# A change to a kernel

A Trainium2 kernel in raw Bass. Each change is traced through the code before it is run; then its result is given, and at the end why.

## The inputs

From the reference program:

~~~python
D_MODEL = 1024
BATCH = 1
SEQ = 1024
DEPTH = 2
GRID_W = 64
CTX_LEN = 256
N_GROUPS = 4
GROUP_W = D_MODEL // N_GROUPS
MIX_W = N_GROUPS * GROUP_W
N_H = 4
HEAD_DIM = GROUP_W // N_H
ROT_DIM = HEAD_DIM // 2
ROPE_THETA = 10000.0
Q_BLOCK = 128
DIFF_QK = HEAD_DIM // 2
MLA_Q_RANK = D_MODEL // 4
MLA_KV_RANK = D_MODEL // 8
MLA_NOPE = HEAD_DIM
MLA_ROPE = ROT_DIM
GLA_DK = HEAD_DIM // 2
GLA_GATE_RANK = 16
GLA_GATE_NORM = 16.0
RET_DK = HEAD_DIM // 2
CHUNK = 64
FFN_HIDDEN = -(-8 * D_MODEL // (3 * 256)) * 256
RMS_EPS = 1e-6
IN_SIZES = (
    N_H * 2 * DIFF_QK, N_H * 2 * DIFF_QK, N_H * HEAD_DIM,
    MLA_Q_RANK, MLA_KV_RANK, MLA_ROPE,
    N_H * GLA_DK, N_H * GLA_DK, N_H * HEAD_DIM, N_H * HEAD_DIM,
    GLA_GATE_RANK, GLA_GATE_RANK,
    N_H * RET_DK, N_H * RET_DK, N_H * HEAD_DIM, N_H * HEAD_DIM,
)
IN_WIDTH = sum(IN_SIZES)
IN_SPLITS = tuple(int(s) for s in np.cumsum(IN_SIZES)[:-1])
kernel_name = 'hybrid_parallel_group_dit_trunk'
def setup_inputs(seed: int = 0) -> dict:
    key = jax.random.key(seed)
    ks = jax.random.split(key, 22)
    def nrm(k, shape, s):
        return jax.random.normal(k, shape, jnp.float32) * s
    eps = 2.0 ** (-5.0 - np.arange(N_H))
    ret_logit = jnp.asarray(np.log((1.0 - eps) / eps).astype(np.float32))
    return {
        'x': nrm(ks[0], (BATCH, SEQ, D_MODEL), 1.0),
        'c': nrm(ks[1], (BATCH, D_MODEL), 1.0),
        'ctx': nrm(ks[2], (BATCH, CTX_LEN, D_MODEL), 1.0),
        'c_ctx': nrm(ks[3], (D_MODEL,), 1.0),
        'ada_w': nrm(ks[4], (DEPTH, D_MODEL, 6 * D_MODEL), 0.5 * D_MODEL ** -0.5),
        'ada_b': nrm(ks[5], (DEPTH, 6 * D_MODEL), 0.02),
        'norm_g': 1.0 + nrm(ks[6], (DEPTH, 4, D_MODEL), 0.02),
        'w_in': nrm(ks[7], (DEPTH, D_MODEL, IN_WIDTH), D_MODEL ** -0.5),
        'diff_lam': nrm(ks[8], (DEPTH, 4, DIFF_QK), 0.1),
        'diff_norm': 1.0 + nrm(ks[9], (DEPTH, HEAD_DIM), 0.02),
        'mla_q_norm': 1.0 + nrm(ks[10], (DEPTH, MLA_Q_RANK), 0.02),
        'mla_kv_norm': 1.0 + nrm(ks[11], (DEPTH, MLA_KV_RANK), 0.02),
        'mla_w_uq': nrm(ks[12], (DEPTH, MLA_Q_RANK, N_H * (MLA_NOPE + MLA_ROPE)), MLA_Q_RANK ** -0.5),
        'mla_w_ukv': nrm(ks[13], (DEPTH, MLA_KV_RANK, N_H * (MLA_NOPE + HEAD_DIM)), MLA_KV_RANK ** -0.5),
        'gla_w_gate': nrm(ks[14], (DEPTH, 2, GLA_GATE_RANK, N_H * GLA_DK), GLA_GATE_RANK ** -0.5),
        'gla_b_gate': nrm(ks[15], (DEPTH, 2, N_H * GLA_DK), 0.1),
        'gla_norm': 1.0 + nrm(ks[16], (DEPTH, HEAD_DIM), 0.02),
        'ret_decay': ret_logit + nrm(ks[17], (DEPTH, 2, N_H), 0.01),
        'ret_norm': 1.0 + nrm(ks[18], (DEPTH, HEAD_DIM), 0.02),
        'w_out': nrm(ks[19], (DEPTH, MIX_W, D_MODEL), MIX_W ** -0.5),
        'ffn_w_in': nrm(ks[20], (DEPTH, D_MODEL, 2 * FFN_HIDDEN), D_MODEL ** -0.5),
        'ffn_w_out': nrm(ks[21], (DEPTH, FFN_HIDDEN, D_MODEL), FFN_HIDDEN ** -0.5),
    }
def setup_inputs(seed=0):
    import zlib
    import numpy as np
    out = dict(_drawn_inputs(seed))
    spreads = {}
    factors = {'diff_lam': 5.914,
     'diff_norm': 8.0,
     'mla_q_norm': 8.0,
     'mla_kv_norm': 8.0,
     'gla_b_gate': 5.286,
     'gla_norm': 8.0,
     'ret_norm': 8.0}
    for name, (base, spread) in spreads.items():
        noise = np.random.default_rng([zlib.crc32(name.encode()), seed]).standard_normal(out[name].shape)
        drawn = base * np.exp(spread * noise) if base else spread * noise
        out[name] = jnp.asarray(drawn.astype(out[name].dtype))
    for name, factor in factors.items():
        out[name] = (out[name] * factor).astype(out[name].dtype)
    return out
~~~

## The kernel

This version passes the check below. Parts that the changes do not touch are left out, as marked.

~~~python
from contextlib import ExitStack
import concourse.bass as bass
from concourse import mybir
F32 = mybir.dt.float32
F32R = mybir.dt.float32r
ALU = mybir.AluOpType
ACT = mybir.ActivationFunctionType
AX = mybir.AxisListType
P = 128
BANK = 512
D = 1024
KD = D // P
CTX, LAT = 256, 1024
N = CTX + LAT
NT = N // P
CT = CTX // P
DEPTH = 2
NH = 4
HD = 64
DK = 32
# ... lines 21 to 44 left out
OUTS = 2 * NH
R_H = 0
R_A = KD * N
R_QKD = R_A
R_GR = R_QKD + 4 * N
R_QM = R_GR + 4 * N
R_KM = R_QM + 4 * N
R_VM = R_KM + 4 * N
R_VD = R_VM + NT * 256
R_GZ = R_VD + NT * 256
# ... lines 55 to 66 left out
def build(nc, t):
    ctx = ExitStack()
    with ctx:
        def sb(name, shape):
            return ctx.enter_context(nc.sbuf_tensor(name, shape, F32))
        made = {}
        def sem(name):
            if name not in made:
                made[name] = ctx.enter_context(nc.semaphore(name))
            return made[name]
        proj = nc.dram_tensor("proj", [N, IN_W], F32).ap()
        att = nc.dram_tensor("att", [N, 512], F32).ap()
        scans = nc.dram_tensor("scans", [N, 512], F32).ap()
# ... lines 80 to 83 left out
        def region(start, *dims, parts=P, dtype=F32):
            size = 1
            for d in dims:
                size *= d
            assert start + size <= ARENA
            key = (start, size, dtype is F32R)
            if key not in placed:
                name = f"{'part' if dtype is F32R else 'region'}_{start}_{size}"
                placed[key] = nc.alloc_sbuf_tensor_at(name, [P, size], dtype, offset=arena_at + 4 * start)
            a = placed[key][0:parts, :]
            if len(dims) == 2:
                a = a.rearrange("p (a b) -> p a b", a=dims[0])
            if len(dims) == 3:
                a = a.rearrange("p (a b c) -> p a b c", a=dims[0], b=dims[1])
            if len(dims) == 4:
                a = a.rearrange("p (a b c d) -> p a b c d", a=dims[0], b=dims[1], c=dims[2])
            return a
        def region_r(start, *dims):
            return region(start, *dims, dtype=F32R)
        psum = ctx.enter_context(nc.psum_tensor("psum", [P, 8 * BANK], F32))
        def bank(b, n=BANK, parts=P):
            return psum[0:parts, b * BANK:b * BANK + n]
        ident = sb("ident", [P, P])
# ... lines 107 to 110 left out
        heads = sb("heads", [P, NH])
# ... lines 112 to 164 left out
        for _n in NORMS:
# ... lines 166 to 170 left out
            _c += (_n["y"] is not None) + (_n["pre"] is not None)
# ... lines 172 to 175 left out
        def blocks(l):
            before = len(spans(0)) if l else 0
            return [(before + j, a, n) for j, (a, n) in enumerate(spans(first_token(l, True)))]
        def back(l, block=None):
            j = 0 if block is None else block[0] - (len(spans(0)) if l else 0) + 1
# ... lines 181 to 183 left out
            if block is None:
# ... lines 185 to 187 left out
        def unit_slots(w_at, block, size):
            second = w_at + 5 * size if block is None else H_HI + 2 * N if block[1] + block[2] == N else w_at
# ... lines 190 to 192 left out
        WF = [[W_AT + (3 * half + i) * KD * P for i in range(3)] for half in range(2)]
# ... lines 194 to 196 left out
        def take(*dims, parts=P):
            size = 1
            for d in dims:
                size *= d
            start = _at[0]
            _at[0] += -(-size // 8) * 8
            return region(start, *dims, parts=parts)
        T_IN = [region(R_H + s * IN_W, IN_W) for s in range(2)]
        T_RD, T_RM, T_RR = take(16, DK), [take(1, DK) for _ in range(2)], take(8, DK)
        T_S = [(take(n, DK), take(n, DK)) for n in (16, 1, 8, NH)]
        T_QN = [take(3, P) for _ in range(2)]
        T_QNT, T_GT = take(3, P), take(P, parts=2 * GR)
        T_G = [region(lam_at + 6 * DK + s * (2 * P + 2 * GR), 2 * P + 2 * GR) for s in range(2)]
        T_MQ, T_MK = take(NH, MQ), take(NH, MQ)
        def in_steps(eng, count, parts):
            lag = max(i for i, _ in parts)
            peeled = lag + lag % 2
            def step(t, s, known):
                for i, part in parts:
                    if known is None or 0 <= known - i < count:
                        part(t - i, (s - i) % 2)
            for t in range(peeled):
                step(t, t % 2, t)
            with eng.Fori(peeled // 2, count // 2) as u:
                for s in range(2):
                    step(2 * u + s, s, None)
            for t in range(count, count + lag):
                step(t, t % 2, t)
# ... lines 225 to 229 left out
        ORDER = list(range(CT - 1, -1, -1)) + list(range(NT - 1, CT - 1, -1))
        CHUNKS = list(range(CC - 1, -1, -1)) + list(range(NC - 1, CC - 1, -1))
        _at[0] = R_VD
        VR = [take(NH, HD) for _ in range(4)]
        QBD = [[take(NH, P)] for _ in range(2)]
        KDTR = [take(2, NH, DK) for _ in range(2)]
# ... lines 236 to 238 left out
        for _s in range(2):
            QBD[_s].append(take(NH, P))
        MB = [take(NH * P) for _ in range(2)]
        SBDG = [take(2, 2, NH, HD) for _ in range(2)]
        KDTG = [take(2, 2, P) for _ in range(2)]
        assert _at[0] <= R_B + 4 * N
        _at[0] = R_B + 4 * N
        SBDR = [take(2, NH, HD) for _ in range(2)]
        MF = [take(NH, P) for _ in range(2)]
        SO = [take(NH * HD) for _ in range(2)]
        RMASK, RTMP = take(NH, P), take(2, NH, P)
        QDR = [take(2, P) for _ in range(2)]
        ST_R = take(NT, 2, HD)
        edge = take(2 * P)
        assert _at[0] <= ARENA
        ST_G = region(R_GZ, NC, 2, HD)
        LOADS = 4 * NT
        _at[0] = R_H
        A_QM = take(NH, P, parts=MQ)
# ... lines 258 to 264 stand in the diff
        A_OUT = region(R_GZ + NH * N, NT, OUTS * HD)
        Q_AT = R_GZ + NH * N + NT * OUTS * HD
        Q_STACK = region_r(Q_AT, 2, NH, P)[0:STACK]
        Q_HI = Q_AT + 2 * NH * P
        assert Q_HI + 2 * N <= ARENA
        K_HI, K_LO = R_H, R_H + 2 * N
        assert _at[0] <= R_A
# ... lines 272 to 320 stand in the diff
            if l == 0:
                out.append(Att(0, CT, 0, CT, 0))
                steps = CT * OUTS
            out.append(Att(CT, NT - CT, NT if l else CT, NT, steps))
            return out
        _at[0] = R_A
        F_HM = [take(D) for _ in range(2)]
        F_G = [take(512) for _ in range(2)]
        F_SG = [take(512) for _ in range(2)]
        F_SQ, F_OUTG = take(D), take(D)
        F_SS, F_RS = take(16), [take(16) for _ in range(2)]
        ADA_ROWS0 = region(R_B, ADA_FIRST * P, parts=2)
        F_ADA = [take(ADA_T, KD, BANK) for _ in range(2)]
        F_ROWS = take(ADA_T * BANK, parts=2)
        def fin_loop(l):
            return (0, NT, 0) if l == 0 else (CT, NT - CT, NT // 2)
# ... lines 337 to 349 left out
        def _(sp):
            for dst, name in ((ident, "c_ident"), (rope, "c_rope"), (heads, "c_heads"), (steps, "c_steps"), (sil_in, "cond")):
# ... lines 352 to 378 left out
            def norm(i):
# ... lines 380 to 387 left out
                if n["y"] is not None:
                    last = n["pre"] is None
# ... lines 390 to 414 left out
            def scan(l):
                tiles = proj.rearrange("(t p) c -> p t c", p=P)
                outs = scans.rearrange("(t p) c -> p t c", p=P)
# ... lines 418 to 427 left out
                def store(m):
                    part, n = m // NT, m % NT
                    if part % 2:
# ... lines 431 to 433 left out
                        sp.dma_start(outs[:, ORDER[n], at:at + 256], SO[r % 2]).then_inc(sem(f"so_out{r % 2}"), 16)
# ... lines 435 to 438 left out
                for m in range(LOADS - 4, LOADS):
                    store(m)
                for r in range(2):
                    sp.wait_ge(sem(f"so_out{r}"), 16 * NT * (l + 1))
                handover("sp", sp)
            def stack(l):
                sp.dma_start(region(R_VD, NT, 256), proj.rearrange("(t p) c -> p t c", p=P)[:, :, COL["dv"]:COL["dv"] + 256]
                             ).then_inc(sem("vd_in"), 16)
                sp.wait_ge(sem("vd_in"), 16 * (l + 1))
                handover("sp", sp)
# ... lines 449 to 455 stand in the diff
                handover("sp", sp)
            def finish(l):
                c0, count, base = fin_loop(l)
                sp.dma_start(F_OUTG, t["out_g"][l].partition_broadcast(P)).then_inc(sem("outg_in"), 16)
                with sp.Fori(0, count // 2) as u:
                    for s in range(2):
                        sp.wait_ge(sem("fin_turned"), 2 * base + 2 * u + s + 1)
                        tok = c0 + 2 * u + s
                        def rows(a):
# ... lines 465 to 470 left out
            def project_back(l, block=None):
                per, kk, _, _, w_at, units, _, _, _ = back(l, block)
                w = t["w_out"] if block is None else t["ffn_out"]
                raw = unit_slots(w_at, block, kk * P)[0]
                alone = int(raw[0] == raw[1])
                with sp.Fori(0, KD // 2) as u:
                    for s in range(2):
                        for j in range(per):
                            slot = j if per == 2 else s
                            sp.wait_ge(sem("wb_ready"), units + per * (2 * u + s) + j + 1 + alone)
                            sp.dma_start(region(raw[slot], kk * P), w[l, 2 * u + s, :, j * kk * P:(j + 1) * kk * P]
                                         ).then_inc(sem(f"wb_in{slot}"), 16)
                handover("sp", sp)
            def hidden(l, block):
                with sp.Fori(0, KH) as u:
                    for half in range(2):
                        sp.wait_ge(sem(f"wf_ready{half}"), block[0] * KH + u + 1)
                        sp.dma_start(region(WF[half][0], KD * P), t["ffn_in"][l, u, half]
                                     ).then_inc(sem(f"wf_in{half}"), 16)
# ... lines 490 to 506 left out
        def _(pe):
            mm = nc.tensor.matmul
            def mm3(out, a, b, start, stop):
                mm(out, a[0], b[0], start=start, stop=False)
                mm(out, a[0], b[1], start=False, stop=False)
                return mm(out, a[1], b[0], start=False, stop=stop)
# ... lines 513 to 515 left out
            def modulation_rows(b, w):
                for k in range(KD):
                    last = mm(bank(b, parts=2), sil[:, 2 * k:2 * k + 2], w[:, k, :], start=(k == 0), stop=(k == KD - 1))
                return last
            def modulation_turn(b, rows, n_m):
                for m in range(n_m):
                    last = nc.tensor.transpose(bank(b)[:, 2 * m:2 * m + 2], rows[:, m * P:(m + 1) * P], ident[0:2, 0:2])
                return last
            def first_modulation():
                pe.wait_ge(sem("sil_ready"), 1)
                for c in range(ADA_FIRST // ADA_M):
                    pe.wait_ge(sem(f"ada0_in{c}"), 16)
                    modulation_rows(c, region(R_H + c * ADA_M * D, KD, BANK)).then_inc(sem("ada0_made"), 1)
# ... lines 529 to 531 left out
            def norm(i):
                n = NORMS[i]
                c0 = n["c0"]
                if n["y"] is not None:
                    for c, w in spans(c0):
                        last = mm(psum[:, c - c0:c - c0 + w], ones[:], region(SQ_SUM, N)[:, c:c + w], start=True, stop=True)
                    last.then_inc(sem("sq_read"), 1)
                if n["pre"] is not None:
                    if n["y"] is not None:
# ... lines 541 to 605 left out
            def scan(l):
# ... lines 607 to 609 left out
                def turn_keys(g, n):
# ... lines 611 to 613 left out
                    elif g:
                        pe.wait_ge(sem("scm_kept"), base + NT - 1 + n)
                    out = bank(at % 2)
                    if g:
                        pe.wait_ge(sem("keys_ready"), l + 1)
                        for d in range(2):
                            last = nc.tensor.transpose(out[:, d * P:(d + 1) * P], E[d][:, KDE, n * P:(n + 1) * P], ident[:])
                    else:
                        last = nc.tensor.transpose(out[:, 0:P], region(R_GR, 4, N)[:, 3, n * P:(n + 1) * P], ident[:])
                    last.then_inc(sem("kt_turned"), 1)
                def increments(g, n):
# ... lines 625 to 631 left out
                    for d in range(2):
                        out = bank(2 + 4 * d + at % 2)
                        for c in range(2 if g else 1):
                            col = c * HD
                            for h in range(NH):
                                keys = KDTG[n % 2][:, c, d, h * DK:(h + 1) * DK] if g else KDTR[n % 2][:, d, h, :]
                                last = mm(out[h * DK:(h + 1) * DK, col:col + HD], keys, VR[m % 4][:, h, :], start=True,
                                          stop=True, skip_group_check=True)
                    last.then_inc(sem("u_made"), 1)
                def scores(g, r):
                    at, tile = NT * g + r, ORDER[r]
                    pe.wait_ge(sem("qbd_ready"), base + at + 1)
                    if g and r == 0:
                        pe.wait_ge(sem("u_fwd"), base + 2 * NT)
                        pe.wait_ge(sem("u_bwd"), base + 2 * NT)
                    if at >= 2:
                        pe.wait_ge(sem("scm_kept"), base + at - 1)
                    for d in range(2 if g else 1):
                        keys = E[d][:, KS] if g else region(R_GR, 4, N)[:, 3]
                        last = mm(bank(2 * d + r % 2), keys[:, tile * P:(tile + 1) * P],
                                  QBD[r % 2][d].rearrange("p h i -> p (h i)"), start=True, stop=True)
                    last.then_inc(sem("sc_made"), 1)
                def outputs(g, r):
                    at, tile = NT * g + r, ORDER[r]
                    m = 2 * NT * g + NT + r
                    out = bank(4 + r % 2, BANK if g else NH * HD)
# ... lines 658 to 662 left out
                    for d in range(2):
# ... lines 664 to 666 left out
                        mm(out, q, state, start=(d == 0), stop=False, skip_group_check=True)
                    pe.wait_ge(sem("scm_joined" if g else "scm_kept"), (NT * l if g else base) + r + 1)
                    wait_values(m)
                    for h in range(NH):
                        v = VR[m % 4][:, h, :]
                        if g:
                            part, v = out.rearrange("p (c h e) -> p c h e", c=2, h=NH)[:, :, h, :], v.unsqueeze(1).to_broadcast([P, 2, HD])
                        else:
                            part = out[:, h * HD:(h + 1) * HD]
                        last = mm(part, MF[r % 2][:, h, :], v, start=False, stop=(h == NH - 1), skip_group_check=True)
                    last.then_inc(sem("so_made"), 1)
                for g in range(2):
                    for n in range(NT + 1):
                        if n < NT:
                            turn_keys(g, n)
                        if n:
                            increments(g, n - 1)
                    for r in range(NT + 1):
                        if r < NT:
                            scores(g, r)
                        if r:
                            outputs(g, r - 1)
# ... lines 689 to 695 stand in the diff
                        if m in (1, 7):
# ... lines 697 to 702 stand in the diff
                            c, j = (2 * h + r - 1) // NH, (2 * h + r - 1) % NH
                            q, k = Q_STACK[:, c, j, :], K_STACK[c][:, j, :]
                        for c, w in (spans(0) if a.nk == NT else [(0, CTX)]):
                            at = 3 * (m % 2) * BANK + c
                            last = mm(psum[:, at:at + w], q, k[:, c:c + w], start=True, stop=True)
                        last.then_inc(sem("scored"), 1)
                    def turn(i, q, p):
                        n = a.step(i, q, p)
                        h = q // 2
                        if p == 0 and q % 2 == 0:
                            pe.wait_ge(sem("exp_done"), a.maps(i, 3 * h) + 1)
                        if p == 0 and q % 2 == 1:
                            pe.wait_ge(sem("maps_joined"), a.heads(i, h) + 1)
                        if begun(n):
                            pe.wait_ge(sem("pt_kept"), n)
                        src = (A_PD if q % 2 else A_PM)[h % 2]
                        first, end = a.pieces[p]
                        for kt in range(first, end):
# ... lines 721 to 744 stand in the diff
            def finish(l):
                c0, count, base = fin_loop(l)
                def modulate(t, s):
                    pe.wait_ge(sem(f"ada_in{s}"), 8 * ADA_T * (t - s) + 16 * ADA_T)
                    pe.wait_ge(sem("rows_kept"), t + 1)
                    for j in range(ADA_T):
                        last = modulation_rows(4 + j, F_ADA[s][:, j])
                    last.then_inc(sem("rows_made"), 1)
                def turn_tile(t, s):
                    T = 2 * base + t
# ... lines 755 to 760 left out
                    for k in range(KD):
                        last = nc.tensor.transpose(bank(2 * s + k // 4)[:, (k % 4) * P:(k % 4 + 1) * P],
                                                   F_HM[s][:, k * P:(k + 1) * P], ident[:])
# ... lines 764 to 766 left out
                in_steps(pe, count, [(1, turn_tile)] + ([(0, modulate)] if l == 0 else []))
                handover("pe", pe)
            def project_back(l, block=None):
                per, kk, src_at, _, w_at, units, chunks, t0, n = back(l, block)
                src = [region_r(at, KD if per == 1 else KH, N if per == 1 else FFN_T) for at in src_at]
                pieces = spans(t0) if per == 1 else [(0, n)]
                first = t0 if per == 1 else 0
                _, hi, lo = unit_slots(w_at, block, kk * P)
                with pe.Fori(0, KD // 2) as u:
                    for s in range(2):
                        for j in range(per):
                            slot = j if per == 2 else s
                            w = [region_r(at, kk, P) for at in (hi[slot], lo[slot])]
                            pe.wait_ge(sem("wb_ready"), units + per * (2 * u + s) + j + 3)
                            if j == 0:
                                pe.wait_ge(sem("yb_kept"), chunks + 2 * u + s + 1)
                            for a, m in pieces:
                                out = psum[:, 3 * s * BANK + a - first:3 * s * BANK + a - first + m]
                                for k in range(kk):
                                    last = mm3(out, [x[:, k, :] for x in w], [x[:, j * kk + k, a:a + m] for x in src],
                                               start=(j == 0 and k == 0), stop=(j == per - 1 and k == kk - 1))
                            last.then_inc(sem("yb_made"), 1)
                handover("pe", pe)
            def hidden(l, block):
                index, t0, n = block
                h = [region_r(at, KD, N) for at in (H_HI, H_LO)]
                with pe.Fori(0, KH) as u:
                    for half in range(2):
                        w = [region_r(at, KD, P) for at in WF[half][1:]]
                        pe.wait_ge(sem(f"wf_ready{half}"), index * KH + u + 2)
                        pe.wait_ge(sem("up_done" if half else "silu_done"), index * KH + u + 1)
                        for k in range(KD):
                            last = mm3(bank(half, n), [x[:, k, :] for x in w], [x[:, k, t0:t0 + n] for x in h],
                                       start=(k == 0), stop=(k == KD - 1))
                        last.then_inc(sem("up_made" if half else "gate_made"), 1)
# ... lines 802 to 818 left out
        def _(act):
# ... lines 820 to 824 left out
            def first_modulation():
                for c in range(ADA_FIRST // ADA_M):
                    act.wait_ge(sem("ada0_made"), c + 1)
                    nc.scalar.copy(ADA_ROWS0[:, c * BANK:(c + 1) * BANK], bank(c, parts=2)
# ... lines 829 to 940 left out
            def scan(l):
# ... lines 942 to 975 left out
                def keep_keys(n):
# ... lines 977 to 982 left out
                    for c in range(2):
                        rows = slice(c * CH, (c + 1) * CH)
                        last = nc.scalar.copy(KDTG[n % 2][rows, c].rearrange("p d k -> p (d k)"),
                                              bank(at % 2, 2 * P)[rows, :])
                    last.then_inc(sem("kdt_made1"), 1)
                def keep_increments(g, n):
                    at = NT * g + n
                    act.wait_ge(sem("u_made"), base + at + 1)
                    if g == 0:
                        if n != CT:
                            nc.scalar.copy(ST_R[:, n - 1 if n else NT - 1, 1, :], bank(6 + at % 2, HD))
                    else:
                        u = bank(6 + at % 2, 2 * HD).rearrange("p (c e) -> p c e", c=2)
                        if n in (0, CT):
                            nc.scalar.copy(ST_G[:, 2 * n, 1, :], u[:, 1, :])
                            if n == 0:
                                nc.scalar.copy(ST_G[:, NC - 1, 1, :], u[:, 0, :])
                        else:
                            nc.scalar.copy(ST_G[:, 2 * n - 1:2 * n + 1, 1, :], u)
                    act.drain().then_inc(sem("u_bwd"), 1)
                def spread_states(g, r):
# ... lines 1004 to 1007 left out
                    elif g == 0:
                        act.wait_ge(sem("zeros_r_set"), l + 1)
                    for h in range(NH):
                        rows = slice(h * DK, (h + 1) * DK)
                        if g:
                            last = nc.scalar.copy(SBDG[r % 2][rows, :, :, h, :],
                                                  ST_G[rows, 2 * tile:2 * tile + 2].rearrange("p c d e -> p d c e"))
                        else:
                            last = nc.scalar.copy(SBDR[r % 2][rows, :, h, :], ST_R[rows, tile])
                    last.then_inc(sem("sbd_ready"), 1)
                def keep_outputs(g, r):
# ... lines 1019 to 1022 left out
                    for c in range(2 if g else 1):
                        rows = slice(c * CH, (c + 1) * CH) if g else slice(0, P)
                        last = nc.scalar.copy(SO[at % 2][rows, :], bank(4 + r % 2)[rows, c * 256:(c + 1) * 256])
# ... lines 1026 to 1049 left out
            def stack(l):
                qk = region(R_QKD, 4, N)
                nc.scalar.copy(region_r(K_HI, 2, N), qk[:, 2:4, :]).then_inc(sem("qk_hi"), 1)
                nc.scalar.copy(region_r(Q_HI, 2, N), qk[:, 0:2, :]).then_inc(sem("qk_hi"), 1)
                act.drain()
                for c in range(2):
                    for j in range(NH):
                        nc.scalar.copy(K_STACK[c][0:DK, j, :], region_r(K_HI, 2, N)[j * DK:(j + 1) * DK, c, :].bitcast(F32))
                handover("act", act)
            def attend(l):
                for a in att_loops(l):
                    def soften(m, i):
                        h, r = m // 3, m % 3
                        act.wait_ge(sem("max_ready"), a.maps(i, m) + 1)
                        out = (A_PM[h % 2], A_PD[h % 2], A_PW)[r]
                        if r < 2 and (begun(i) or h >= 2):
                            act.wait_ge(sem("turned"), a.step(i, 2 * h - 3 + r, 0))
                        if r == 2 and begun(a.heads(i, h)):
                            act.wait_ge(sem("maps_joined"), a.heads(i, h))
                        at = 3 * (m % 2) * BANK
                        activation(out[:, 0:a.nk * P], psum[:, at:at + a.nk * P], ACT.Exp, bias=A_NM[:, m:m + 1],
# ... lines 1071 to 1082 stand in the diff
                        if i is not None:
                            soften(m, i)
                    att_tiles(a.count, act, slot)
                handover("act", act)
            def finish(l):
                c0, count, base = fin_loop(l)
                def square(t, s):
                    T = 2 * base + t
                    act.wait_ge(sem(f"fin_in{s}"), 64 * base + 32 * (t - s) + 64)
                    act.wait_ge(sem("fin_ss"), T + 1)
# ... lines 1093 to 1095 left out
                def rstd(t, s):
                    T = 2 * base + t
                    act.wait_ge(sem("fin_ss"), T + 2)
                    activation(F_RS[s], F_SS, ACT.Ln, scale=1.0 / HD, bias=eps[:, 0:1])
                    act.drain()
                    activation(F_RS[s], F_RS[s], ACT.Exp, scale=-0.5).then_inc(sem("fin_rs"), 1)
                def keep_rows(t, s):
                    act.wait_ge(sem("rows_made"), t + 3)
                    act.wait_ge(sem("rows_turned"), t + 1)
                    nc.scalar.copy(F_ROWS, psum[0:2, 4 * BANK:(4 + ADA_T) * BANK]).then_inc(sem("rows_kept"), 1)
                def keep(t, s):
                    act.wait_ge(sem("fin_turned"), 2 * base + t + 3)
                    for b in range(2):
                        last = nc.scalar.copy(region_r(MIX_HI, KD, NT, P)[:, 4 * b:4 * b + 4, c0 + t, :],
                                              bank(2 * s + b).rearrange("p (j c) -> p j c", j=4))
                    last.then_inc(sem("fin_kept_a"), 1)
                in_steps(act, count, ([(1, keep_rows)] if l == 0 else []) + [(0, square), (0, rstd), (1, keep)])
                handover("act", act)
            def project_back(l, block=None):
                per, kk, _, dst_at, w_at, units, chunks, t0, n = back(l, block)
                raw, hi, _ = unit_slots(w_at, block, kk * P)
                def chunk(c, s, is_first):
                    for j in range(per):
                        m = units + per * c + j
                        slot = j if per == 2 else s
                        act.wait_ge(sem(f"wb_in{slot}"), 8 * (m - slot) + 16)
                        act.wait_ge(sem("yb_made"), m + 1)
                        nc.scalar.copy(region_r(hi[slot], kk * P), region(raw[slot], kk * P)
# ... lines 1124 to 1126 left out
                def keep(c, s):
                    act.wait_ge(sem("sq_added"), chunks + c + 1)
                    act.wait_ge(sem("yb_made"), units + per * (c + 1) + 2)
                    activation(region(SQ_NEW, N)[:, t0:t0 + n], psum[:, 3 * s * BANK:3 * s * BANK + n], ACT.Square
                               ).then_inc(sem("sq_made"), 1)
                    nc.scalar.copy(region(dst_at, KD, N)[:, c, t0:t0 + n], psum[:, 3 * s * BANK:3 * s * BANK + n]
# ... lines 1133 to 1140 left out
            def hidden(l, block):
                index, t0, n = block
                def part(u, half):
                    act.wait_ge(sem(f"wf_in{half}"), 16 * (index * KH + u + 1))
                    act.wait_ge(sem("up_made" if half else "gate_made"), index * KH + u + 1)
                    nc.scalar.copy(region_r(WF[half][1], KD * P), region(WF[half][0], KD * P)
                                   ).then_inc(sem(f"wf_hi{half}"), 1)
# ... lines 1148 to 1151 left out
                def product_part(u):
                    act.wait_ge(sem("up_done"), index * KH + u + 2)
                    nc.scalar.copy(region_r(ACT_HI, KH, FFN_T)[:, u, 0:n], region(ACT_LO, KH, FFN_T)[:, u, 0:n]
# ... lines 1155 to 1182 left out
        def _(dve):
# ... lines 1184 to 1291 left out
            def rotate(out, x, scratch, tok, nh):
                xc, xs = scratch
                half = DK // 2
# ... lines 1295 to 1300 left out
            def prepare(l):
# ... lines 1302 to 1329 left out
                def keep_queries(t, s):
# ... lines 1331 to 1336 left out
                    rotate(T_MQ[:, :, HD:MQ], q[:, :, HD:MQ], T_S[3], t, NH).then_inc(sem("mq_ready"), 1)
# ... lines 1338 to 1344 left out
            def scan(l):
# ... lines 1346 to 1420 left out
                def backward_states(g, r):
                    at = NT * g + r
                    if r == 0:
                        dve.wait_ge(sem("u_bwd"), base + NT * g + CT)
# ... lines 1425 to 1427 left out
                    for k in ((2 * r, 2 * r + 1) if g else (r,)):
                        if k:
                            c, before = order[k], order[k - 1]
                            fall = dec_v[:, 1, before:before + 1] if g else edge[:, P:P + 1]
                            st = ST_G if g else ST_R
                            v.scalar_tensor_tensor(out=st[:, c, 1, :], in0=st[:, before, 1, :], scalar=fall, in1=st[:, c, 1, :],
                                                   op0=ALU.mult, op1=ALU.add)
                            dve.drain()
                    dve.drain().then_inc(sem("states"), 1)
                def mask_scores(g, r):
# ... lines 1438 to 1442 left out
                    if g:
                        v.tensor_tensor(rows, bank(r % 2), seen[0][:], ALU.mult)
                        last = v.tensor_tensor(MB[r % 2], bank(2 + r % 2), seen[1][:], ALU.mult)
                    else:
                        last = v.tensor_tensor(rows, bank(r % 2), RMASK.rearrange("p h i -> p (h i)"), ALU.mult)
# ... lines 1448 to 1474 left out
                for n in range(NT):
                    forward_states(1, n)
                    if n in (1, 3):
                        d = n // 2
                        v.tensor_tensor(E[d][:, KS], E[d][:, KS], gk, ALU.mult).then_inc(sem("ks_ready"), 1)
# ... lines 1480 to 1485 left out
            def stack(l):
                qk = region(R_QKD, 4, N)
# ... lines 1488 to 1490 left out
                rest(region_r(R_QKD, 2, N), qk[:, 0:2, :], region_r(Q_HI, 2, N))
# ... lines 1492 to 1496 left out
            def attend(l):
                for a in att_loops(l):
                    def greatest(m, i):
                        dve.wait_ge(sem("scored"), a.maps(i, m) + 1)
                        at = 3 * (m % 2) * BANK
                        v.tensor_reduce(A_NM[:, m:m + 1], psum[:, at:at + a.nk * P], AX.X, ALU.max, negate=True
                                        ).then_inc(sem("max_ready"), 1)
                    def join_maps(i, h):
                        m = 3 * h + 1
                        dve.wait_ge(sem("exp_done"), a.maps(i, m) + 2)
                        v.reciprocal(A_LR[:, h:h + 1], A_L[:, m + 1:m + 2])
                        dve.drain()
                        v.scalar_tensor_tensor(out=A_SC[:, h:h + 1], in0=A_L[:, m:m + 1], scalar=neg_lam[:, 0:1],
                                               in1=A_LR[:, h:h + 1], op0=ALU.mult, op1=ALU.mult)
                        dve.drain()
# ... lines 1512 to 1534 stand in the diff
                c0, count, base = fin_loop(l)
                dve.wait_ge(sem("outg_in"), 16 * (l + 1))
                v.tensor_scalar(F_OUTG[:, 0:256], F_OUTG[:, 0:256], 1.0 - lambda_init(l), None, ALU.mult)
                dve.drain()
                def sum_squares(t, s):
                    T = 2 * base + t
                    dve.wait_ge(sem("fin_rs"), T + 1)
                    dve.wait_ge(sem("fin_sq"), T + 1)
                    v.tensor_reduce(F_SS, F_SQ.rearrange("p (h d) -> p h d", h=16), AX.X, ALU.add
                                    ).then_inc(sem("fin_ss"), 1)
                def scale(t, s):
# ... lines 1546 to 1548 left out
                    for a, b in ((0, 4), (8, 16)):
                        hv = hm[:, a * HD:b * HD].rearrange("p (h d) -> p h d", d=HD)
                        v.tensor_tensor(hv, hv, F_RS[s][:, a:b].unsqueeze(2).to_broadcast([P, b - a, HD]), ALU.mult)
                    dve.drain()
                    v.tensor_tensor(hm[:, 0:256], hm[:, 0:256], F_OUTG[:, 0:256], ALU.mult)
                    v.tensor_tensor(hm[:, 512:1024], hm[:, 512:1024], F_OUTG[:, 512:1024], ALU.mult)
                    dve.drain()
                    v.tensor_tensor(hm[:, 512:1024], hm[:, 512:1024], F_SG[s], ALU.mult).then_inc(sem("fin_ready"), 1)
# ... lines 1557 to 1567 left out
                in_steps(dve, count, [(1, scale), (2, keep)] + ([(2, keep_columns)] if l == 0 else [])
# ... lines 1569 to 1576 left out
            def project_back(l, block=None):
                per, kk, _, _, w_at, units, chunks, t0, n = back(l, block)
                raw, hi, lo = unit_slots(w_at, block, kk * P)
                total, new = (region(at, N)[:, t0:t0 + n] for at in (SQ_SUM, SQ_NEW))
                def chunk(c, s):
                    for j in range(per):
                        slot = j if per == 2 else s
                        dve.wait_ge(sem("wb_hi"), units + per * c + j + 1)
                        rest(region_r(lo[slot], kk * P), region(raw[slot], kk * P), region_r(hi[slot], kk * P)
# ... lines 1586 to 1599 left out
            def hidden(l, block):
                index, t0, n = block
                def part(u, half):
                    dve.wait_ge(sem(f"wf_hi{half}"), index * KH + u + 1)
                    raw, hi, lo = WF[half]
                    rest(region_r(lo, KD * P), region(raw, KD * P), region_r(hi, KD * P)
                         ).then_inc(sem(f"wf_ready{half}"), 1)
                def product(u):
# ... lines 1608 to 1610 left out
                    v.tensor_tensor(x, region(SILU_AT, n), bank(1, n), ALU.mult).then_inc(sem("up_done"), 1)
# ... lines 1612 to 1637 left out
        def _(pool):
# ... lines 1639 to 1697 left out
            def attend(l):
                for a in att_loops(l):
                    def stack_queries(i, c, is_first):
                        if not is_first:
                            pool.wait_ge(sem("scored"), a.maps(i - 1, 6 + 6 * c))
# ... lines 1703 to 1708 left out
                    def tile(i, is_first):
                        if is_first and a.base:
                            pool.wait_ge(sem("scored"), a.maps(0, 0))
                        stack_queries(i, 0, is_first)
                        if not is_first:
                            pool.wait_ge(sem("scored"), a.maps(i - 1, 10))
# ... lines 1715 to 1764 left out
    at = np.arange(CH, dtype=np.float32)
# ... lines 1766 to 1815 left out
~~~

## The check

Each version is built for the chip and then run in the instruction-level simulator with its race detector on. The run must end, and the outputs must be finite and agree with the reference within bounds. A version can fail by a data race, a semaphore race, a deadlock, NaN or inf, wrong values, a read of memory that it has not written, or a refusal by the build. The simulator fills memory that was never written with NaN and refuses most reads of bytes that still belong to an earlier tile. The race detector takes semaphore waits and drains, with what follows from them, as order. Queue order serves between TensorE's matmuls and transposes, except in the row-tile case below; on another engine it does not order a compute instruction's write after an earlier compute instruction's read, whatever the distance. It also counts as data races, when nothing orders them, two engines on one PSUM bank and 32-partition quadrant, reads included; two matmuls from different row tiles of one tiling mode into one bank and quadrant; and two Pool instructions in which different Q7 cores both read or both write the same 16 partitions, the cores being counted from each operand's start partition. A wait on an engine's compute instruction covers its earlier compute instructions. Most reads of SBUF or PSUM bytes last written under another tensor's name are refused, padding included.

## Change 1, to the kernel above

~~~diff
--- before.py
+++ after.py
@@ -258,7 +258,8 @@
         A_PM = [take(N) for _ in range(2)]
         A_PD = [take(N) for _ in range(2)]
         A_PW = take(N)
-        A_PT = [take(NT, P) for _ in range(2)]
+        A_PT = [[take(NT, P) for _ in range(2)], [region(R_QKD + (2 + j) * N, NT, P) for j in range(2)]]
+        A_OT = take(P)
         A_NM, A_L, A_RL, A_SC, A_LR = take(MAPS), take(MAPS), take(OUTS), take(NH), take(NH)
         STACK = 3 * DK
         K_STACK = [region_r(at, NH, N)[0:STACK] for at in (R_GR, R_GZ)]
@@ -272,49 +273,65 @@
         TURNED, VALUES = 6, 7
         SLOTS = 3 * NH
         HALVES = 2 * SLOTS
-        TURN_LAG, VALUE_LAG = 5, 6
+        TURN_LAG, VALUE_LAG = 5, 10
+        KEEP_SLOTS, BACK_SLOTS = 7, 9
         PIECES = ((0, 4), (4, 8), (8, NT))
+        PRODUCTS = ((0, 3), (3, 6), (6, 8), (8, NT), None, None)
         def begun(count):
             return not (isinstance(count, int) and count == 0)
         def att_pieces(nk):
             return PIECES if nk == NT else ((0, CT), None, None)
+        def att_products(nk):
+            return PRODUCTS if nk == NT else ((0, CT), None, None, None, None, None)
         def att_tiles(count, eng, slot):
             def tile(i, first):
                 for m in range(SLOTS):
-                    def before(lag, j):
+                    def half(lag, j, per):
                         at = 2 * m + j - lag
                         if at >= 0:
-                            return (i, at // 3, at % 3)
-                        return None if first else (i - 1, (at + HALVES) // 3, (at + HALVES) % 3)
+                            return (i, at // per, at % per)
+                        return None if first else (i - 1, (at + HALVES) // per, (at + HALVES) % per)
+                    def head(lag):
+                        if m % 3 != lag % 3:
+                            return None
+                        if m >= lag:
+                            return (i, (m - lag) // 3)
+                        return None if first else (i - 1, (m - lag) // 3 + NH)
                     joins = None
                     if m % 3 == 0 and (m or not first):
                         joins = (i, m // 3 - 1) if m else (i - 1, NH - 1)
-                    slot(m, i, joins, [before(TURN_LAG, j) for j in range(2)], [before(VALUE_LAG, j) for j in range(2)])
+                    slot(m, i, joins, [half(TURN_LAG, j, 3) for j in range(2)], [half(VALUE_LAG, j, 6) for j in range(2)],
+                         head(KEEP_SLOTS), head(BACK_SLOTS))
             tile(0, True)
             with eng.Fori(1, count) as i:
                 tile(i, False)
-            for m in range(VALUE_LAG // 2):
-                def after(lag, j):
+            for m in range(BACK_SLOTS - 2):
+                def after(lag, j, per):
                     at = 2 * m + j - lag + HALVES
-                    return (count - 1, at // 3, at % 3) if at < HALVES else None
-                slot(m, None, None if m else (count - 1, NH - 1), [after(TURN_LAG, j) for j in range(2)],
-                     [after(VALUE_LAG, j) for j in range(2)])
+                    return (count - 1, at // per, at % per) if at < HALVES else None
+                def head_after(lag):
+                    return (count - 1, (m - lag) // 3 + NH) if m % 3 == lag % 3 and m < lag else None
+                slot(m, None, None if m else (count - 1, NH - 1), [after(TURN_LAG, j, 3) for j in range(2)],
+                     [after(VALUE_LAG, j, 6) for j in range(2)], head_after(KEEP_SLOTS), head_after(BACK_SLOTS))
         class Att:
             def __init__(self, first, count, base, nk, steps):
                 self.first, self.count, self.base, self.nk = first, count, base, nk
                 self.pieces = att_pieces(nk)
+                self.products = att_products(nk)
                 self.per = sum(p is not None for p in self.pieces)
                 self.steps = steps
             def maps(self, i, m):
                 return SLOTS * (self.base + i) + m
             def heads(self, i, h):
                 return NH * (self.base + i) + h
-            def outs(self, i, q):
-                return OUTS * (self.base + i) + q
             def step(self, i, q, p):
                 return self.steps + self.per * (OUTS * i + q) + p
             def has(self, at):
                 return at is not None and self.pieces[at[2]] is not None
+            def multiplies(self, at):
+                return at is not None and self.products[at[2]] is not None
+            def last_product(self, p):
+                return p + 1 == sum(x is not None for x in self.products)
         def att_loops(l):
             out = []
             steps = 0 if l == 0 else (CT + (NT - CT) * len(PIECES)) * OUTS
@@ -449,7 +466,7 @@
             def attend(l):
                 for a in att_loops(l):
                     with sp.Fori(0, a.count) as i:
-                        sp.wait_ge(sem("att_kept"), a.outs(i, OUTS))
+                        sp.wait_ge(sem("att_kept"), a.heads(i, NH))
                         sp.dma_start(att.rearrange("(t p) c -> p t c", p=P)[:, a.first + i, :], A_OUT[:, a.first + i, :]
                                      ).then_inc(sem("att_out"), 16)
                     sp.wait_ge(sem("att_out"), 16 * (a.base + a.count))
@@ -689,7 +706,7 @@
                 handover("pe", pe)
             def attend(l):
                 for a in att_loops(l):
-                    def scores(m, i):
+                    def scores(m, i, backs):
                         h, r = m // 3, m % 3
                         if m == 0:
                             pe.wait_ge(sem("qm_staged"), a.base + i + 1)
@@ -697,6 +714,8 @@
                             pe.wait_ge(sem(f"qd_staged{m // 7}"), a.base + i + 1)
                         if begun(i) or m > 1 or a.base:
                             pe.wait_ge(sem("exp_done"), a.maps(i, m) - 1)
+                        if backs:
+                            turn_back(m, *backs)
                         if r == 0:
                             q, k = A_QM[:, h, :], region(R_KM, 4, N, parts=MQ)[:, h, :]
                         else:
@@ -721,24 +740,33 @@
                             last = nc.tensor.transpose(bank(TURNED)[:, (kt - first) * P:(kt - first + 1) * P],
                                                        src[:, kt * P:(kt + 1) * P], ident[:])
                         last.then_inc(sem("turned"), 1)
-                    def values(i, q, p):
-                        pe.wait_ge(sem("pt_kept"), a.step(i, q, p) + 1)
-                        if p == 0 and begun(a.outs(i, q)):
-                            pe.wait_ge(sem("att_kept"), a.outs(i, q))
-                        v = region(R_VD if q % 2 else R_VM, NT, 256)
-                        h = q // 2
-                        for kt in range(*a.pieces[p]):
-                            last = mm(bank(VALUES, HD), A_PT[q % 2][:, kt, :], v[:, kt, h * HD:(h + 1) * HD],
-                                      start=(kt == 0), stop=(kt == a.nk - 1))
-                        if p == a.per - 1:
+                    def values(i, h, p):
+                        first, end = a.products[p]
+                        piece = [j for j, x in enumerate(a.pieces) if x is not None and x[0] < end][-1]
+                        pe.wait_ge(sem("pt_kept"), a.step(i, 2 * h + 1, piece) + 1)
+                        if p == 0 and begun(a.heads(i, h)):
+                            pe.wait_ge(sem("ot_kept"), a.heads(i, h))
+                        for kt in range(first, end):
+                            for w, at in ((1, R_VD), (0, R_VM)):
+                                v = region(at, NT, 256)[:, kt, h * HD:(h + 1) * HD]
+                                last = mm(bank(VALUES, P)[(1 - w) * HD:(2 - w) * HD, :], v, A_PT[h % 2][w][:, kt, :],
+                                          start=(kt == 0), stop=(kt == a.nk - 1), skip_group_check=True)
+                        if a.last_product(p):
                             last.then_inc(sem("pv_made"), 1)
-                    def slot(m, i, joins, turns, products):
+                    def turn_back(m, i, h):
+                        pe.wait_ge(sem("ot_kept"), a.heads(i, h) + 1)
+                        at = (3 * (m % 2) + 2) * BANK + 2 * P
+                        nc.tensor.transpose(psum[:, at:at + P], A_OT, ident[:]).then_inc(sem("turned_back"), 1)
+                    def slot(m, i, joins, turns, products, keeps, backs):
                         if i is not None:
-                            scores(m, i)
+                            scores(m, i, backs)
+                        elif backs:
+                            pe.wait_ge(sem("exp_done"), a.maps(a.count, m - 1))
+                            turn_back(m, *backs)
                         for j in range(2):
                             if a.has(turns[j]):
                                 turn(*turns[j])
-                            if a.has(products[j]):
+                            if a.multiplies(products[j]):
                                 values(*products[j])
                     att_tiles(a.count, pe, slot)
                 handover("pe", pe)
@@ -1071,12 +1099,20 @@
                                    accum_out=A_L[:, m:m + 1]).then_inc(sem("exp_done"), 1)
                     def keep_turned(i, q, p):
                         act.wait_ge(sem("turned"), a.step(i, q, p) + 1)
-                        if p == 0 and (begun(i) or q > 1 or a.base):
-                            act.wait_ge(sem("pv_made"), a.outs(i, q) - 1)
+                        h = q // 2
+                        if p == 0 and (begun(i) or h > 1 or a.base):
+                            act.wait_ge(sem("pv_made"), a.heads(i, h) - 1)
                         first, end = a.pieces[p]
-                        nc.scalar.copy(A_PT[q % 2][:, first:end, :].rearrange("p a b -> p (a b)"),
+                        nc.scalar.copy(A_PT[h % 2][q % 2][:, first:end, :].rearrange("p a b -> p (a b)"),
                                        bank(TURNED, (end - first) * P)).then_inc(sem("pt_kept"), 1)
-                    def slot(m, i, joins, turns, products):
+                    def keep_values(i, h):
+                        act.wait_ge(sem("pv_made"), a.heads(i, h) + 1)
+                        if begun(a.heads(i, h)):
+                            act.wait_ge(sem("turned_back"), a.heads(i, h))
+                        nc.scalar.copy(A_OT, bank(VALUES, P)).then_inc(sem("ot_kept"), 1)
+                    def slot(m, i, joins, turns, products, keeps, backs):
+                        if keeps:
+                            keep_values(*keeps)
                         for at in turns:
                             if a.has(at):
                                 keep_turned(*at)
@@ -1512,23 +1548,24 @@
                         first, other = A_PD[h % 2][:, 0:a.nk * P], A_PW[:, 0:a.nk * P]
                         v.scalar_tensor_tensor(out=first, in0=other, scalar=A_SC[:, h:h + 1], in1=first, op0=ALU.mult,
                                                op1=ALU.add).then_inc(sem("maps_joined"), 1)
-                    def keep_values(i, q):
-                        h = q // 2
-                        rl, m = A_RL[:, q:q + 1], 3 * h + q % 2
-                        v.reciprocal(rl, A_L[:, m:m + 1])
+                    def keep_values(m, i, h):
+                        v.reciprocal(A_RL[:, 2 * h:2 * h + 2], A_L[:, 3 * h:3 * h + 2])
                         dve.drain()
-                        dve.wait_ge(sem("pv_made"), a.outs(i, q) + 1)
-                        at = h * HD if q % 2 else (NH + h) * HD
-                        v.tensor_scalar(A_OUT[:, a.first + i, at:at + HD], bank(VALUES, HD), rl, None, ALU.mult
-                                        ).then_inc(sem("att_kept"), 1)
-                    def slot(m, i, joins, turns, products):
+                        dve.wait_ge(sem("turned_back"), a.heads(i, h) + 1)
+                        back = (3 * (m % 2) + 2) * BANK + 2 * P
+                        for w in range(2):
+                            at = h * HD if w else (NH + h) * HD
+                            last = v.tensor_scalar(A_OUT[:, a.first + i, at:at + HD],
+                                                   psum[:, back + (1 - w) * HD:back + (2 - w) * HD],
+                                                   A_RL[:, 2 * h + w:2 * h + w + 1], None, ALU.mult)
+                        last.then_inc(sem("att_kept"), 1)
+                    def slot(m, i, joins, turns, products, keeps, backs):
+                        if backs:
+                            keep_values(m, *backs)
                         if i is not None:
                             greatest(m, i)
                         if joins:
                             join_maps(*joins)
-                        for at in products:
-                            if a.has(at) and at[2] == a.per - 1:
-                                keep_values(*at[:2])
                     att_tiles(a.count, dve, slot)
                 handover("dve", dve)
             def finish(l):
~~~

### Trace

1. The diff in order.
- Buffers: `A_PT` becomes two pairs, the second at `R_QKD + (2 + j) * N`; new `A_OT`, 128 words.
- Schedule: `VALUE_LAG` 10, `KEEP_SLOTS` 7, `BACK_SLOTS` 9, `PRODUCTS`; the tail of `att_tiles` grows to 7 slots; `outs` is removed, `multiplies` and `last_product` added.
- SP: `att_kept` is counted per head.
- PE: `scores` calls `turn_back`; `values` writes transposed products to bank 7; `turn_back` writes bank 2 or 5, columns 256 to 383; new semaphore `turned_back`.
- ACT: `keep_turned` uses four buffers; `keep_values` copies bank 7 to `A_OT` and increments `ot_kept`.
- DVE: `keep_values` reads the turned-back block and writes `A_OUT`.

2. Space in words: A_QM 512, A_PM 2560, A_PD 2560, A_PW 1280, first A_PT pair 2560, A_OT 128, small tiles 16+16+8+8+8 = 56. The total is 9656, or 38624 bytes, against R_A = 10240 words, or 40960 bytes. It fits. The second pair covers R_QKD+2N to R_QKD+4N, where `stack` read the diff keys. Q_STACK's low part comes from the first 2N words. The handover ending `stack` separates those reads from the writes, as it does for A_PM over K_HI. `keep_turned` writes each piece under the new name before `values` reads it.

3. Product operands: stationary `v` is [128,64], moving `A_PT[h % 2][w][:, kt, :]` is [128,128], and the output is 64 partitions starting at 0 (w=1) or 64 (w=0). Does the interleaving of two groups in bank 7 spoil accumulation? The Trainium skill's "PSUM — Partial Sum Buffer" says that on this chip the first matmul's clear covers the bank only on the 32-partition quadrants written. Quadrants 0-1 and 2-3 are disjoint, so each group keeps its bits. Both use all rows, so no second row tile appears.

4. Values: w=1 uses R_VD and lands on rows 0-63. After `turn_back` these are columns 0-63, read with `(1 - w) * HD` = 0 and stored at `h * HD`. w=0 goes to `(NH + h) * HD`. `A_RL[:, 2h:2h+2]` takes `A_L[:, 3h:3h+2]`, the two divisors. For head 1, `keep_values` runs in the next tile's slot 0, before `greatest(3)` lets exp 3 overwrite column 3, and a drain follows the reciprocal. The mapping is right.

5. First trips of the pipeline, head 0. Products have `at = 2m + j - 10`, so p=0 is at m=5, j=0; full-width p=3 is at m=6, j=1. It needs pt_kept for q=1, piece 2 (turn index 5), which comes at 2m+j=10, slot 5. ACT `keep_values` is at slot 7, after PE slot 6. PE `turn_back` is at slot 9 and waits ot_kept 1. Head 1's first product at slot 8 also waits ot_kept 1, available from ACT slot 7. Buffer reuse: keep_turned for head h begins at slot 3h+2 and waits for product h-2, finished by slot 3h. No cycle here.

6. Middle trip: `head(9)` gives head 0 at m=9, then heads 1, 2, 3 at m=0, 3, 6 of the next tile. In `scores(m, i, backs)` the wait `exp_done >= a.maps(i, m) - 1` frees the score banks of slot m-2, then `turn_back` is issued. That wait can be met: exp m-2 needs only scores m-2, already issued.

7. Does the turned-back block share a bank with scores that follow immediately? At m=3 it lies at (3+2)*512+256, bank 5, columns 256-383. With nk=NT, scores run from 1536 to 2815, so columns 0-255 of bank 5 are written. Between `turn_back` and those matmuls PE has no wait, while DVE reads bank 5 once `turned_back` arrives. Nothing orders the DVE read before the third-bank score. That is a bank conflict in the latent loop. In layer 0's context loop nk=CT: scores use `[(0, CTX)]`, 256 columns in bank 0 or 3 only, so the conflict is absent there.

8. The context loop runs first: base 0, count CT=2, nk=2. Its tail runs `for m in range(BACK_SLOTS - 2)`, m=0..6. `head_after(9)` gives head 1 at m=0, head 2 at m=3, head 3 at m=6. With i None, PE executes `pe.wait_ge(sem("exp_done"), a.maps(a.count, m - 1))`, then `turn_back`.
- `a.maps(2, x)` = 12*(0+2)+x = 24+x.
- `exp_done` is incremented once per `soften`, called only under `if i is not None`: 12 slots for each of two tiles, 24 in all.
- m=0: the wait is 23, met by exp 10 of the last tile. It proceeds.
- m=3: the wait is 24+2 = 26, above 24.

9. Can anything raise `exp_done` beyond 24 while PE waits? ACT's tail only calls `keep_values` and `keep_turned`. The next two increments belong to the latent loop's softens, which need `max_ready`, which needs `scored` from PE's latent scores. Those stand behind the blocked wait on the same in-order queue. `a.base` is 0, so no offset hides it: the latent loop starts at base 2, map 24, and continues the count. The cycle closes: PE waits for exp 25 and 26, which wait for PE. DVE's `keep_values` for head 2 then waits for `turned_back` = 7 (4*1+2+1), SP waits for att_kept 8, and neither arrives.

10. Remaining places: SP's `a.heads(i, NH)` matches one increment per head, and that increment covers the earlier `tensor_scalar`. Bank 7 reuse waits on `ot_kept`; A_OT reuse waits on `turned_back` at heads. Pool's printed waits use `scored` only; its omitted lines cannot unblock a PE semaphore counted by ACT.

11. Weighing: step 7's conflict occurs only once latent attention begins. Step 9's hang is certain on every schedule, in the tail of layer 0's context loop, before that code is reached. The forecast is that the run stops with PE waiting for `exp_done` 26 while it stays at 24.

Verdict before the run: it deadlocks (chance of passing: 2 in 100).

### Result

The version deadlocked.

~~~text
DeadlockException: Deadlock detected!
simulate(): machine quiescent with 13 timeline(s) still parked — deadlock:
  Core 0: PE waits for ACT, ACT waits for PE.
  The program has branches, so an instruction said to be still to come may never run.
  Core 0: PE is stuck at I-3115 (EventSemaphore, just before kernel.py:759): exp_done (Sem191) is 24 and must be >= 26. ACT I-8711 (Activation, kernel.py:1098) would add 1, but comes 1 instruction after I-8709, where ACT is stuck; 47 more instructions would add to it.
  Core 0: ACT is stuck at I-8709 (TensorCopy, kernel.py:1112): turned_back (Sem198) is 6 and must be >= 7. PE I-3116 (Matmult, kernel.py:759) would add 1, but comes 1 instruction after I-3115, where PE is stuck; 17 more instructions would add to it.
  Core 0: DVE is stuck at I-12369 (TensorScalarPtr, kernel.py:1558): turned_back (Sem198) is 6 and must be >= 7. PE I-3116 (Matmult, kernel.py:759) would add 1, but comes 1 instruction after I-3115, where PE is stuck; 17 more instructi
~~~

## Trying a fix

Steps 8 and 9 found it: the PE waits for `exp_done` 26 at 24; the ACT and DVE lines await `turned_back` 7. The message is cut in the DVE line. The tail must ask only for issued exps. Step 7's unguarded DVE read is mended too, by waiting for `att_kept`.

~~~diff
--- before.py
+++ after.py
@@ -758,9 +758,10 @@
                         at = (3 * (m % 2) + 2) * BANK + 2 * P
                         nc.tensor.transpose(psum[:, at:at + P], A_OT, ident[:]).then_inc(sem("turned_back"), 1)
+                        pe.wait_ge(sem("att_kept"), a.heads(i, h) + 1)
                     def slot(m, i, joins, turns, products, keeps, backs):
                         if i is not None:
                             scores(m, i, backs)
                         elif backs:
-                            pe.wait_ge(sem("exp_done"), a.maps(a.count, m - 1))
+                            pe.wait_ge(sem("exp_done"), a.maps(a.count, 0))
                             turn_back(m, *backs)
                         for j in range(2):
~~~

`a.maps(a.count, 0)` is 24 in the context tail, which its own exps reach. The wait for `att_kept` puts the DVE reads of banks 2 and 5 before the next scores, those of the latent loop's first slots included. The DVE reaches that read after the last `greatest` and `join_maps` before it, whose scores are already issued and whose exps PE has waited for before `turn_back`, so no cycle appears. Left-out lines and the latent loop, which has not yet run, carry the remaining risk. Chance of passing: 85 in 100.

The patched version passed the check.

The run confirms both patched waits together under the simulator; the patched version was not run on a chip, and no run tested the `att_kept` wait alone. The patch cures the hang and keeps the change. It orders more than the banks need: PE holds all of a slot's scores for DVE's read, though only the third-bank piece shares its bank.

## Why change 1 failed

The deciding rule is semaphore arithmetic in the code, confirmed by the message: a wait in the tail may ask for no more exps than the loop's slots have issued, because `soften` runs only under `if i is not None` and the next loop's exps need scores that stand behind the wait on PE's queue. Before the change the tail's PE work was turns and products. `turn` waits on `exp_done` only at piece 0 of an even `q`, which never falls in the tail, so nothing there could outrun the count. A chip would hang too (not run): the printed program gives no increment that could release the wait.

The trace in hindsight. Steps 8 and 9 decided it, and their counts match the message. Step 6's reason that exp m-2 "needs only scores m-2" is too narrow: `soften` also waits on `turned` and `maps_joined`, whose increments come from earlier slots, so that wait can still be met. Step 9 names the DVE party but leaves out ACT's own wait on `turned_back` for head 3. Step 7's conflict was not reached in the failing run. It holds for bank 2 as well, and also at the passage from the context tail's last block to the first latent scores, which step 7 does not consider. In the patched version PE waits for `att_kept` of the head right after each `turn_back`, so DVE's read is over before the next scores in either place. Step 10 rested partly on left-out Pool lines; they played no part in the reported cycle.

To carry over. When a software pipeline's drain slots reuse a wait indexed by slot number, compare each target with the total increments the loop makes, and check whether the producer still runs in those slots.
